# A change to a kernel

A Trainium2 kernel in raw Bass. Each change is traced through the code before it is run; then its result is given, and at the end why.

## The inputs

From the reference program:

~~~python
D_MODEL = 1024
BATCH = 1
SEQ = 512
DEPTH = 2
ATT_WIDTH = D_MODEL // 2
ATT_DIM = 64
ATT_HEADS = ATT_WIDTH // ATT_DIM
ATT_KV_HEADS = 2
KV_WIDTH = ATT_KV_HEADS * ATT_DIM
ROPE_DIM = ATT_DIM // 4
ROPE_THETA = 500000.0
CMP_BLOCK = 32
CMP_STRIDE = 16
SEL_BLOCK = 64
SEL_TOPK = 16
WINDOW = 512
Q_BLOCK = 128
FORCE_BONUS = 1.0e4
M_WIDTH = D_MODEL - ATT_WIDTH
M_HEADS = 4
M_DIM = M_WIDTH // M_HEADS
M_CHUNK = 64
M_CONV = 4
D_FF = ((8 * D_MODEL // 3 + 127) // 128) * 128
FFN_CONV = 3
RMS_EPS = 1e-6
IN_SIZES = (ATT_WIDTH, KV_WIDTH, KV_WIDTH, KV_WIDTH, KV_WIDTH, KV_WIDTH, KV_WIDTH,
            3 * ATT_HEADS, 2 * M_WIDTH, M_WIDTH, 2 * M_HEADS, M_WIDTH)
IN_COLS = sum(IN_SIZES)
kernel_name = 'hybrid_nsa_mlstm_convffn_adaln'
_drawn_inputs = setup_inputs
def setup_inputs(seed: int = 0) -> dict:
    key = jax.random.key(seed)
    ks = jax.random.split(key, 24)
    n = jax.random.normal
    L_ = DEPTH
    x = n(ks[0], (BATCH, SEQ, D_MODEL), jnp.float32)
    c = n(ks[1], (BATCH, D_MODEL), jnp.float32)
    offset = jax.random.randint(ks[2], (BATCH, 1), 0, 4096, dtype=jnp.int32)
    positions = offset + jnp.arange(SEQ, dtype=jnp.int32)[None, :]
    f_bias = jnp.linspace(3.0, 6.0, M_HEADS, dtype=jnp.float32)[None, :] + 0.1 * n(ks[3], (L_, M_HEADS))
    i_bias = 0.1 * n(ks[4], (L_, M_HEADS))
    return {
        'x': x,
        'c': c,
        'positions': positions,
        'norm1_g': 1.0 + 0.05 * n(ks[5], (L_, D_MODEL)),
        'norm2_g': 1.0 + 0.05 * n(ks[6], (L_, D_MODEL)),
        'ada_w': n(ks[7], (L_, D_MODEL, 6 * D_MODEL)) * (0.5 * D_MODEL ** -0.5),
        'ada_b': 0.02 * n(ks[8], (L_, 6 * D_MODEL)),
        'w_in': n(ks[9], (L_, D_MODEL, IN_COLS)) * D_MODEL ** -0.5,
        'cmp_pos': 0.1 * n(ks[10], (L_, 2, CMP_BLOCK, ATT_DIM)),
        'cmp_w1': n(ks[11], (L_, 2, CMP_BLOCK * ATT_DIM, ATT_DIM)) * (CMP_BLOCK * ATT_DIM) ** -0.5,
        'cmp_w2': n(ks[12], (L_, 2, ATT_DIM, ATT_DIM)) * ATT_DIM ** -0.5,
        'att_norm_g': 1.0 + 0.05 * n(ks[13], (L_, ATT_WIDTH)),
        'm_conv_w': n(ks[14], (L_, M_CONV, 2 * M_WIDTH)) * M_CONV ** -0.5,
        'm_conv_b': 0.02 * n(ks[15], (L_, 2 * M_WIDTH)),
        'm_gate_b': jnp.concatenate([i_bias, f_bias], axis=-1),
        'm_norm_g': 1.0 + 0.05 * n(ks[16], (L_, M_WIDTH)),
        'w_out': n(ks[17], (L_, D_MODEL, D_MODEL)) * D_MODEL ** -0.5,
        'ffn_up': n(ks[18], (L_, D_MODEL, 2 * D_FF)) * D_MODEL ** -0.5,
        'ffn_conv_w': n(ks[19], (L_, FFN_CONV, D_FF)) * FFN_CONV ** -0.5,
        'ffn_conv_b': 0.02 * n(ks[20], (L_, D_FF)),
        'ffn_down': n(ks[21], (L_, D_FF, D_MODEL)) * D_FF ** -0.5,
        'final_g': 1.0 + 0.05 * n(ks[22], (D_MODEL,)),
    }
def setup_inputs(seed=0):
    import zlib
    import numpy as np
    out = dict(_drawn_inputs(seed))
    spreads = {}
    factors = {'norm2_g': 2.8, 'att_norm_g': 3.295, 'm_conv_b': 8.0, 'm_norm_g': 3.756, 'ffn_conv_b': 8.0}
    for name, (base, spread) in spreads.items():
        noise = np.random.default_rng([zlib.crc32(name.encode()), seed]).standard_normal(out[name].shape)
        drawn = base * np.exp(spread * noise) if base else spread * noise
        out[name] = __import__('jax').numpy.asarray(drawn.astype(out[name].dtype))
    for name, factor in factors.items():
        out[name] = (out[name] * factor).astype(out[name].dtype)
    return out
~~~

## The kernel

This version passes the check below. Parts that the changes do not touch are left out, as marked.

~~~python
from contextlib import ExitStack
import numpy as np
import concourse.bass as bass
from concourse import mybir
dt = mybir.dt
F32, F32R, BF16 = dt.float32, dt.float32r, dt.bfloat16
ALU = mybir.AluOpType
ACT = mybir.ActivationFunctionType
AX = mybir.AxisListType
P = 128
D = 1024
T = 512
L = 2
KD = D // P
TT = T // P
F = 2816
KF = F // P
NH, DH, NG = 8, 64, 2
R = NH // NG
MH, MD = 4, 128
# ... lines 21 to 36 left out
U_QKV, U_MV, U_MO, U_MQK, U_OUT, U_UP, U_DOWN, UNITS = 0, 6, 8, 10, 14, 18, 40, 52
SLOT = 2048
RAW, HI = 3, 2
# ... lines 40 to 42 left out
DOWN_K = [(0, 8), (8, 15), (15, 22)]
CREDIT = 2
LOW = 32
PB = 6
# ... lines 47 to 66 left out
def slot_of(u):
    return (u + (u >= U_DOWN)) % RAW
def slot_need(u):
    before = [v for v in range(u) if slot_of(v) == slot_of(u)]
    return before[-1] + 1 if before else max(v for v in range(UNITS) if slot_of(v) == slot_of(u)) - UNITS + 1
def build(nc, x, c, positions, norm1_g, norm2_g, ada_w, ada_b, w_in, cmp_pos, cmp_w1, cmp_w2,
# ... lines 73 to 75 left out
    with ctx:
# ... lines 77 to 83 left out
        xT = place("xT", [P, KD, T])
        qm = place("qm", [P, NH, T], F32R, at=cursor[0])
        h_hi = place("h_hi", [P, KD, T], F32R)
# ... lines 87 to 89 left out
        h_lo = place("h_lo", [P, KD, T], F32R)
        raw_at = cursor[0]
        w_raw = place("w_raw", [P, RAW, SLOT])
        w_lo = place("w_lo", [P, RAW, SLOT], F32R, at=raw_at)
        w_hi = place("w_hi", [P, HI, SLOT], F32R)
        sq = place("sq", [P, T])
        diag = place("diag", [P, TT, P], at=cursor[0] - 4 * T)
        hm_at = cursor[0]
        hm = place("hm", [P, 3, T])
        asum = place("asum", [P, 2, T], at=hm_at)
        craw = [sq[:], hm[:, 2, :], late_craw[:, 0, :], late_craw[:, 1, :]]
        ident = place("ident", [P, P])
# ... lines 102 to 105 left out
        ones = place("ones", [P, P])
        eps = place("eps", [P, 1])
        ms = place("ms", [P, TT])
        root = place("root", [P, TT])
# ... lines 110 to 113 left out
        mod = place("mod", [P, 48])
# ... lines 115 to 153 left out
        late = mix.at
# ... lines 155 to 196 left out
        psum = ctx.enter_context(nc.psum_tensor("psum", [P, 8, T], F32))
        bank = [psum[:, i, :] for i in range(8)]
        def sem(name):
            return ctx.enter_context(nc.semaphore(name))
        s_w = [sem(f"s_w{i}") for i in range(RAW)]
        s_a = [sem(f"s_a{i}") for i in range(ARING)]
        s_e = [sem(f"s_e{i}") for i in range(EARLY)]
        s_n = [sem(f"s_n{i}") for i in range(2)]
        s_nused = sem("s_nused")
        s_asum, s_ag = sem("s_asum"), sem("s_ag")
        s_cw = sem("s_cw")
        s_x, s_par, s_pos, s_out = sem("s_x"), sem("s_par"), sem("s_pos"), sem("s_out")
        s_const, s_ang, s_sin = sem("s_const"), sem("s_ang"), sem("s_sin")
        s_prT, s_pall, s_cact, s_xT = sem("s_prT"), sem("s_pall"), sem("s_cact"), sem("s_xT")
# ... lines 211 to 219 stand in the diff
        s_vone = sem("s_vone")
        s_cv1, s_cv2, s_cv3 = sem("s_cv1"), sem("s_cv2"), sem("s_cv3")
        s_craw = sem("s_craw")
        s_rope = sem("s_rope")
        s_ift, s_ib, s_ln, s_rows, s_col, s_acol = (sem(n) for n in
                                                    ("s_ift", "s_ib", "s_ln", "s_rows", "s_col", "s_acol"))
        s_tp, s_thi, s_tev = sem("s_tp"), sem("s_thi"), sem("s_tev")
        s_hid, s_hids, s_cmp, s_cmpev = sem("s_hid"), sem("s_hids"), sem("s_cmp"), sem("s_cmpev")
        s_cS, s_csub, s_cexp, s_cT, s_cTev, s_cO, s_cev = (sem(n) for n in (
            "s_cS", "s_csub", "s_cexp", "s_cT", "s_cTev", "s_cO", "s_cev"))
        s_gat = sem("s_gat")
        s_S, s_nm, s_ST, s_exp, s_PV = (sem(n) for n in ("s_S", "s_nm", "s_ST", "s_exp", "s_PV"))
        s_nr, s_nrow = sem("s_nr"), sem("s_nrow")
        s_qm = sem("s_qm")
        s_gated, s_comb, s_asq = sem("s_gated"), sem("s_comb"), sem("s_asq")
        s_mS, s_mW, s_mWS = sem("s_mS"), sem("s_mW"), sem("s_mWS")
        s_mO, s_mev = sem("s_mO"), sem("s_mev")
        s_rt2, s_mixa, s_mixm = sem("s_rt2"), sem("s_mixa"), sem("s_mixm")
        s_mT, s_mhi, s_mlo = sem("s_mT"), sem("s_mhi"), sem("s_mlo")
        s_xu = sem("s_xu")
        s_y1, s_y2, s_z, s_fv, s_fhi, s_flo = (sem(n) for n in (
            "s_y1", "s_y2", "s_z", "s_fv", "s_fhi", "s_flo"))
        s_fin, s_yT, s_yev = sem("s_fin"), sem("s_yT"), sem("s_yev")
        block = ctx.enter_context(nc.Block())
        def pair(i):
            return bank[2 * i], bank[2 * i + 1]
# ... lines 246 to 256 left out
        def unit_used(eng, l, u):
            eng.wait_ge(s_used, l * UNITS + (u + 1 + CREDIT))
# ... lines 259 to 288 left out
        def _(sp):
# ... lines 290 to 297 left out
            def load(l, u, parts):
                parts = list(parts)
                sp.wait_ge(s_used, l * UNITS + slot_need(u) + CREDIT)
                for dst, src in parts:
                    sp.dma_start(dst, src).then_inc(s_w[slot_of(u)], 16)
# ... lines 303 to 361 left out
            for l in range(L):
# ... lines 363 to 391 left out
                for d in range(UNITS - U_DOWN):
# ... lines 393 to 401 left out
        def _(pool):
            g = nc.gpsimd
            g.memset(ident[:], 0.0)
# ... lines 405 to 407 left out
            g.memset(ones[:], 1.0)
            g.memset(cmask[:], 0.0)
            g.memset(eps[:], EPS)
            pool.drain()
            for m in (ident, identb):
# ... lines 413 to 418 left out
            g.affine_select(out=cmask[:], in_=cmask[:], compare_op=ALU.is_ge, fill=NEG, base=-(CB - 1),
                            pattern=[[P, TT], [-CS, NCP]], channel_multiplier=1)
            pool.drain().then_inc(s_const, 1)
            pool.drain().then_inc(s_flo, CREDIT)
            def low(l, u):
# ... lines 424 to 438 stand in the diff
                                w_hi[:, u % HI, 0:n].bitcast(F32), ALU.subtract).then_inc(s_lo, 1)
            def square(first, norm, c8):
                pool.wait_ge(s_xu, first + c8 + 1)
                if c8 == 0:
                    pool.wait_ge(s_ss, norm - 1)
                    g.tensor_tensor(hm[:, 2, :], xT[:, 0, :], xT[:, 0, :], ALU.mult)
                else:
                    g.tensor_tensor(sq[:], xT[:, c8, :], xT[:, c8, :], ALU.mult)
                    pool.drain()
                    g.tensor_tensor(hm[:, 2, :], hm[:, 2, :], sq[:], ALU.add)
                if c8 == KD - 3:
                    pool.drain().then_inc(s_sqa, 1)
                else:
                    pool.drain()
            low(0, 0)
# ... lines 454 to 460 stand in the diff
                for u in range(2, 15):
                    if u in (4, 5):
                        low_part(l, u, 4 * 288)
                    else:
                        low(l, u)
                unit_used(pool, l, U_OUT - 1)
                for b in range(2, NBLK):
                    g.tensor_tensor(block_q(qm, b), block_q(qk, b).bitcast(F32),
                                    ones[:, 0:1].unsqueeze(2).broadcast_to([P, R, P]), ALU.mult).then_inc(s_qm, 1)
                for b, (t, gr) in enumerate(BLOCKS):
                    pool.wait_ge(s_gated, l * NBLK + b + 1)
                    o3 = mixt[:, t, gr * R * DH:(gr + 1) * R * DH].rearrange("p (h d) -> p h d", h=R)
                    for br in range(2):
                        g.tensor_tensor(o3, o3, t12[:, b % 2, br], ALU.add)
# ... lines 475 to 479 left out
                    g.tensor_tensor(sqb[:], o3, o3, ALU.mult).then_inc(s_comb, 1)
                low(l, 15)
                for q in range(4):
                    for c8 in (2 * q, 2 * q + 1):
                        if c8 < KD - 2:
# ... lines 485 to 491 stand in the diff
                        .then_inc(s_flo, 1)
                for f in range(KF):
                    if f + 2 + U_UP < U_DOWN:
                        low(l, U_UP + 2 + f)
                    else:
                        d = f + 2 + U_UP - U_DOWN
                        k0, k1 = DOWN_K[d % 3]
                        low_part(l, U_DOWN + d, (k1 - k0) * 256)
                    hidden_low(l, f)
                for q in range(4):
                    for d in range(3 * q + 2, min(3 * q + 5, UNITS - U_DOWN)):
                        k0, k1 = DOWN_K[d % 3]
                        low_part(l, U_DOWN + d, (k1 - k0) * 256)
# ... lines 505 to 507 left out
                if l + 1 < L:
                    low(l + 1, 0)
        @block.scalar
        def _(act):
# ... lines 512 to 516 left out
            def rope_tables():
# ... lines 518 to 520 left out
                act.wait_ge(s_ang, 2)
                for i in range(2):
                    last = s.activation(cos[:, :, i, :], angn[:], ACT.Sin)
                last.then_inc(s_sin, 1)
                act.wait_ge(s_const, 1)
                s.activation(pick[:], ident[:, 0:MH], ACT.Copy)
# ... lines 527 to 539 stand in the diff
                r = slot_of(u)
                before = sum(slot_of(v) == r for v in range(u))
                per = sum(slot_of(v) == r for v in range(UNITS))
                act.wait_ge(s_w[r], l * (32 * per) + 32 * (before + 1))
                act.wait_ge(s_used, l * UNITS + u - 1 + CREDIT)
                s.activation(w_hi[:, u % HI, 0:n], w_raw[:, r, 0:n], ACT.Copy).then_inc(s_hi, 1)
            def width(u):
                if u in (4, 5):
                    return 4 * 288
                if u >= U_DOWN:
                    k0, k1 = DOWN_K[(u - U_DOWN) % 3]
# ... lines 551 to 564 stand in the diff
            for t in range(TT):
                s.activation(hm[:, 0:2, :].rearrange("p a b -> p (a b)"), xtok[:, t, :], ACT.Square,
                             accum_out=ms[:, t:t + 1])
                act.drain()
            s.activation(root[:], ms[:], ACT.Sqrt, bias=eps[:, 0:1], scale=1.0 / D).then_inc(s_rt, 1)
            act.wait_ge(s_pall, 1)
            s.activation(cact[:], par_all[:].rearrange("p a b -> p (a b)")[:, CROW:CROW + KD], ACT.Silu)\
                .then_inc(s_cact, 1)
            for c8 in range(KD):
                act.wait_ge(s_xT, c8 + 1)
                s.activation(xT[:, c8, :], bank[c8 % 6], ACT.Copy).then_inc(s_xu, 1)
            rope_tables()
            high(0, 0)
            for l in range(L):
# ... lines 579 to 581 left out
                def conv_first(c8):
                    s.activation(mqk[:, c8, :], bank[c8 % 4], ACT.Identity, bias=par[:, MB + c8:MB + c8 + 1],
                                 scale=par[:, MW + 3 * KD + c8:MW + 3 * KD + c8 + 1]).then_inc(s_cv1, 1)
# ... lines 585 to 587 left out
                def high_of(j, scale):
                    act.wait_ge(s_tp, l * NJ + (j - J_K + 4 if j >= J_K else j + 8) + 1)
                    b = T_BANK[(j - J_K + 4 if j >= J_K else j + 8) % 4]
                    s.activation(qk[:, j, :], bank[b], ACT.Copy, scale=scale).then_inc(s_thi, 1)
                def sigmoids():
                    for t in range(TT):
                        projected(act, l, 4, t)
                        s.activation(mixt[:, t, T:D], bank[t], ACT.Sigmoid).then_inc(s_moev, 1)
                    s.activation(gat[:], gif[:, :, 0:NGATE], ACT.Sigmoid).then_inc(s_gat, 1)
                def max_rows(b):
# ... lines 598 to 601 left out
                    for h in range(R):
                        last = s.activation(low_q(b)[DH:DH + 2 * R, h, :], rows, ACT.Copy,
                                            scale=own[DH:DH + 2 * R, h:h + 1])
                    last.then_inc(s_nrow, 1)
                for u in range(U_OUT):
# ... lines 607 to 620 left out
                    if u == 1:
                        for t in range(TT):
                            projected(act, l, 0, t)
                            s.activation(tok[:, 0:NH, t, :].rearrange("p h (s d) -> p h s d", s=2),
                                         bank[t].rearrange("p (h s d) -> p h s d", h=NH, s=1)
                                         .broadcast_to([P, NH, 2, DH]), ACT.Copy).then_inc(s_qev, 1)
# ... lines 627 to 646 left out
                    if u == U_MQK + 1:
# ... lines 648 to 652 left out
                        s.activation(fe[:], fe[:], ACT.Ln, bias=ones[0:MH, 0:1]).then_inc(s_ln, 1)
# ... lines 654 to 656 left out
                for z, (b, kb) in enumerate(STEPS):
# ... lines 658 to 668 left out
                    if z == NZ - 2:
# ... lines 670 to 672 left out
                        s.activation(acol[:, 1], cols[:, 1], ACT.Exp, scale=-1.0).then_inc(s_acol, 1)
                        act.drain()
                def mixer_high(c8):
                    act.wait_ge(s_mT, l * KD + c8 + 1)
                    s.activation(h_hi[:, c8, :], bank[c8 % 4], ACT.Copy,
                                 scale=par[:, MG + c8:MG + c8 + 1]).then_inc(s_mhi, 1)
                for h in range(MH + 1):
                    if h < MH:
                        for j in range(TT):
# ... lines 682 to 686 left out
                            s.activation(mw[:, z % 3, 0:n], mix_pair(z)[1][:, 0:n], ACT.Exp,
                                         bias=acol[:, 0, j, h:h + 1]).then_inc(s_mW, 1)
                    if h == 1:
                        act.wait_ge(s_asq, l * NBLK + NBLK)
                        s.activation(ssq2[:, :, 0:NH], ssq[:, :, 0:NH], ACT.Sqrt, bias=eps[:, 0:1],
                                     scale=1.0 / DH).then_inc(s_rt2, 1)
# ... lines 693 to 712 left out
                def hidden_step(l, f):
                    unit_used(act, l, U_UP + f)
                    a_ps = pair(f % 3)[0]
                    s.activation(fy[:, f % 2, :], a_ps, ACT.Identity, bias=par[:, FB + f:FB + f + 1],
                                 scale=par[:, FW + 2 * KF + f:FW + 2 * KF + f + 1]).then_inc(s_y1, 1)
# ... lines 718 to 736 left out
        def _(dve):
# ... lines 738 to 747 left out
            v.tensor_tensor(ang[:], posf[:].unsqueeze(2).broadcast_to([P, TT, HALF]),
                            invf[:].unsqueeze(1).broadcast_to([P, TT, HALF]), ALU.mult)
            dve.drain()
            MAGIC = 12582912.0
            v.tensor_scalar(angn[:], ang[:], float(1 / (2 * np.pi)), MAGIC, ALU.mult, ALU.add)
            dve.drain()
            v.tensor_scalar(angn[:], angn[:], MAGIC, None, ALU.subtract)
            for step in (C1, C2, C3):
                dve.drain()
                v.scalar_tensor_tensor(out=ang[:], in0=angn[:], scalar=-step, in1=ang[:], op0=ALU.mult, op1=ALU.add)
            dve.drain()
            v.tensor_scalar(angn[:], ang[:], float(np.pi / 2), None, ALU.add)
# ... lines 760 to 763 left out
            v.tensor_tensor(angn[:], angn[:], over[:], ALU.add)
# ... lines 765 to 769 left out
                last = v.tensor_copy(par_all[:, i, 0:tile_rows[i]], bank[7][:, i * P:i * P + tile_rows[i]])
            last.then_inc(s_pall, 1)
            dve.wait_ge(s_const, 1)
            v.tensor_reduce(out=branch[:], in_=ident[:, DH:DH + 2 * R].rearrange("p (h b) -> p b h", b=2),
                            axis=AX.X, op=ALU.add)
# ... lines 775 to 805 stand in the diff
            def x_update(l, gate, before=None):
                for q in range(4):
                    if before is not None:
                        before(q)
                    if q == 3:
                        dve.wait_ge(s_half, 2 * l + (1 if gate == 16 else 2))
                    else:
                        unit_used(dve, l, U_OUT + q if gate == 16 else U_DOWN + 3 * q + 2)
                    for e in range(2):
                        c8 = 2 * q + e
# ... lines 816 to 823 stand in the diff
                    k = j % 2 * (KD // 2) + kk
                    if k == 0:
                        last = v.tensor_scalar(acc, cols[:, kk, :], cact[:, k:k + 1], None, ALU.mult)
                    else:
                        last = v.scalar_tensor_tensor(out=acc if k < KD - 1 else asum0[:, j // 2 % 2, :],
                                                      in0=cols[:, kk, :], scalar=cact[:, k:k + 1], in1=acc,
                                                      op0=ALU.mult, op1=ALU.add)
# ... lines 831 to 836 left out
            def ada(unit):
                g, half = divmod(unit, 2)
                if half == 0:
                    dve.drain()
                    dve.wait_ge(s_ag, g - 1)
# ... lines 842 to 844 left out
                elif unit < AOUT:
# ... lines 846 to 850 left out
                for kk in range(KD // 2):
# ... lines 852 to 856 left out
                    else:
                        last = v.scalar_tensor_tensor(out=acc if k < KD - 1 else asum[:, g % 2, :], in0=cols[:, kk, :],
                                                      scalar=cact[:, k:k + 1], in1=acc, op0=ALU.mult, op1=ALU.add)
# ... lines 860 to 875 left out
            def modulation(n, c0, c1):
                dve.wait_ge(s_ag, n)
# ... lines 878 to 888 left out
            for j in range(2, EARLY):
                if j == EARLY - 1:
                    dve.wait_ge(s_ag, EARLY // 2 - 2)
# ... lines 892 to 894 left out
                if j == 2:
                    dve.wait_ge(s_xu, 3)
                early(j)
            for l in range(L):
# ... lines 899 to 909 left out
                for i in range(TT, 3 * TT):
                    group, t = i // TT, i % TT
                    projected(dve, l, group, t)
                    ps = bank[i % PB]
# ... lines 914 to 973 left out
                for h in range(NH):
                    dve.wait_ge(s_thi, l * (NJ - 4) + 4 + h + 1)
                    low = qk[DH:P, h, :]
                    v.scalar_tensor_tensor(out=low, in0=bank[T_BANK[h % 4]][DH:P, :], scalar=DH ** -0.5,
                                           in1=low.bitcast(F32), op0=ALU.mult, op1=ALU.subtract).then_inc(s_tev, 1)
# ... lines 979 to 1013 left out
                for t in range(TT):
                    v.tensor_tensor(csc[:, t], csc[:, t], cmx[:, t, :].unsqueeze(2).broadcast_to([P, NH, NCP]),
                                    ALU.subtract).then_inc(s_csub, 1)
# ... lines 1017 to 1055 left out
                def maxima(m):
# ... lines 1057 to 1059 left out
                    for i, e in enumerate(max_events(m)):
# ... lines 1061 to 1066 left out
                        v.tensor_reduce(out=out, in_=src, axis=AX.X, op=ALU.max, negate=True).then_inc(s_nm, 1)
                for m in range(WHOLE):
                    maxima(m)
                def gated(b):
                    t, gr = BLOCKS[b]
                    dve.wait_ge(s_PV, l * NZ + LAST[b] + 1)
                    ps = psum[:, 4:6, 0:R * (DH + 1)].rearrange("p b (h d) -> p b h d", h=R)
# ... lines 1074 to 1101 left out
                def mixer_low(c8):
                    dve.wait_ge(s_mhi, l * KD + c8 + 1)
                    v.scalar_tensor_tensor(out=h_lo[:, c8, :], in0=bank[c8 % 4],
                                           scalar=par[:, MG + c8:MG + c8 + 1], in1=h_hi[:, c8, :].bitcast(F32),
                                           op0=ALU.mult, op1=ALU.subtract).then_inc(s_mlo, 1)
                def head_out(h):
                    for e in range(2):
                        dve.wait_ge(s_mO, l * 8 + 2 * h + e + 1)
                        ps = bank[6 + e][:, 0:2 * (MD + 1)].rearrange("p (t d) -> p t d", t=2)
# ... lines 1111 to 1165 left out
                def hidden_step(l, f):
# ... lines 1167 to 1173 left out
                    v.scalar_tensor_tensor(out=y[:, 2:T], in0=a_ps[:, 0:T - 2],
                                           scalar=par[:, FW + f:FW + f + 1], in1=y[:, 2:T],
                                           op0=ALU.mult, op1=ALU.add).then_inc(s_y2, 1)
# ... lines 1177 to 1194 left out
            dve.wait_ge(s_rb, 2 * L + 1)
            for c8 in range(KD):
                if c8 >= 3:
                    dve.wait_ge(s_yT, c8 - 2)
                v.scalar_tensor_tensor(out=hm[:, c8 % 3, :], in0=xT[:, c8, :],
# ... lines 1200 to 1202 left out
        def _(pe):
# ... lines 1204 to 1207 left out
            for i in range(4):
                n = tile_rows[i]
                last = nc.tensor.transpose(bank[7][:, i * P:i * P + n], prow[0:n, i, :], ident[0:n, 0:n])
            last.then_inc(s_prT, 1)
            pe.wait_ge(s_x, 16 * TT)
            for c8 in range(KD):
                if c8 >= 6:
                    pe.wait_ge(s_xu, c8 - 5)
                for t in range(TT):
                    last = nc.tensor.transpose(bank[c8 % 6][:, t * P:(t + 1) * P],
                                               xtok[:, t, c8 * P:(c8 + 1) * P], ident[:])
                last.then_inc(s_xT, 1)
            def ada_sums(g, src=asum):
                pe.wait_ge(s_asum, g + 1)
                if g in (AUNITS // 2, AUNITS - 2):
                    pe.wait_ge(s_mod, 4 if g == AUNITS // 2 else 5)
                for i in range(4):
                    at = 4 * (g % (AUNITS // 2)) + i
# ... lines 1226 to 1245 stand in the diff
                      triT[:].unsqueeze(1).broadcast_to([P, TT, P]), start=True, stop=True)
            def three(ps, l_hi, l_lo, r_hi, r_lo, first, last):
                m(ps, l_hi, r_hi, start=first, stop=False)
                m(ps, l_hi, r_lo, start=False, stop=False)
                return m(ps, l_lo, r_hi, start=False, stop=last)
            def tile_free(l, group, t):
                if group < 3:
# ... lines 1253 to 1255 left out
                    elif b >= 0:
                        pe.wait_ge(s_qev, l * TT + b + 1)
                elif group == 3:
# ... lines 1259 to 1262 left out
            def token_unit(l, u, n, between=None):
                group = u // 2
                pe.wait_ge(s_lo, l * UNITS + u + 1)
                for kk in range(4):
# ... lines 1267 to 1269 left out
                    for t in range(TT):
                        if k == 0:
                            tile_free(l, group, t)
                        tile = slice(t * P, (t + 1) * P)
                        b = (group * TT + t) % PB if group < 3 else t
                        ps, hi = bank[b][:, 0:n], w_hi[:, u % HI, kk * n:(kk + 1) * n]
                        m(ps, h_hi[:, k, tile], hi, start=k == 0, stop=False)
                        m(ps, h_hi[:, k, tile], w_lo[:, slot_of(u), kk * n:(kk + 1) * n], start=False, stop=False)
                        if u >= 2:
                            last = m(ps, h_lo[:, k, tile], hi, start=False, stop=k == KD - 1)
                            if k == KD - 1 and t < TT - 1:
                                last.then_inc(s_proj, 1)
                    for t in range(TT if u < 2 else 0):
                        if t == 0:
                            pe.wait_ge(s_hlo, l * 2 * KD + k + 1)
                        last = m(bank[t][:, 0:n], h_lo[:, k, t * P:(t + 1) * P],
                                 w_hi[:, u % HI, kk * n:(kk + 1) * n], start=False, stop=k == KD - 1)
# ... lines 1287 to 1290 left out
                    if between is not None:
                        between(kk)
            def column_unit(u, banks, nk, rhs, first, last, ready=None, between=None):
                for kk in range(nk):
                    if ready is not None:
                        ready(kk)
                    for e in range(2):
                        at = kk * 256 + e * P
                        hi, lo = rhs(kk)
                        ins = three(banks[e], w_hi[:, u % HI, at:at + P], w_lo[:, slot_of(u), at:at + P], hi, lo,
                                    first and kk == 0, last and kk == nk - 1)
                    if kk == nk - 1:
                        ins.then_inc(s_used, 1)
                    if between is not None:
                        between(kk)
            def last_unit(u, banks, nk, rhs, first, n, spare):
                for e in range(2):
                    for kk in range(nk):
                        if e == 1 and kk == nk - 3:
                            sum_squares(n, (0,))
                        if e == 1 and kk == nk - 1:
                            sum_squares(n, (1,))
                        at = kk * 256 + e * P
                        hi, lo = rhs(kk)
# ... lines 1315 to 1323 stand in the diff
            def h_of(k):
                return h_hi[:, k, :], h_lo[:, k, :]
            spread(0)
            pe.wait_ge(s_cact, 1)
            for i in range(4):
# ... lines 1329 to 1334 left out
            last.then_inc(s_ag, 1)
# ... lines 1336 to 1339 left out
            for l in range(L):
# ... lines 1341 to 1349 left out
                def transpose_chunk(n):
# ... lines 1351 to 1353 left out
                    elif n in (1, 2):
                        pe.wait_ge(s_ib, l + 1)
                    elif n == 3:
# ... lines 1357 to 1419 left out
                def maxima(n):
# ... lines 1421 to 1423 left out
                    for i, e in enumerate(max_events(n)):
# ... lines 1425 to 1428 left out
                        if n < WHOLE:
                            ps = bank[6 + e % 2][:, 0:2 * keys].rearrange("p (b n) -> p b n", b=2)
# ... lines 1431 to 1433 left out
                        else:
                            ps = bank[6 + e % 2]
# ... lines 1436 to 1480 left out
                for i in range(4):
                    u = U_MQK + i
                    pe.wait_ge(s_lo, l * UNITS + u + 1)
# ... lines 1484 to 1489 left out
                def key_scores(z):
# ... lines 1491 to 1501 left out
                    for br in range(2):
                        ps = bank[2 * (z % 2) + br].rearrange("p (h q) -> p h q", h=R)
# ... lines 1504 to 1520 left out
                def sources(z):
# ... lines 1522 to 1530 left out
                    ps, bc = mix_pair(z)
# ... lines 1532 to 1572 left out
                def mixed_chunk(c8):
# ... lines 1574 to 1576 left out
                    for t in range(TT):
                        last = nc.tensor.transpose(bank[c8 % 4][:, t * P:(t + 1) * P],
                                                   mixt[:, t, c8 * P:(c8 + 1) * P], ident[:])
                    last.then_inc(s_mT, 1)
                pe.wait_ge(s_mixa, l + 1)
                for c8 in range(KD // 2):
                    mixed_chunk(c8)
                for q in range(4):
# ... lines 1585 to 1591 stand in the diff
                                mixed_chunk(c8)
                        pe.wait_ge(s_mlo, l * KD + kk + 1)
                    if q == 3:
                        last_unit(u, pair((q + 2) % 3), KD, h_of, True, 2 * l + 1, 2)
                    else:
                        column_unit(u, pair((q + 2) % 3), KD, h_of, True, True, mixed if q == 0 else None, beside_ada(u))
                def up(l, f):
                    pe.wait_ge(s_lo, l * UNITS + U_UP + f + 1)
                    pe.wait_ge(s_fv, l * KF + f - 2 + CREDIT)
                    for kk in range(KD):
                        if f == 0:
                            pe.wait_ge(s_hhi, l * 2 * KD + KD + kk + 1)
                            for e in range(2):
                                at = kk * 256 + e * P
                                ps = pair(f % 3)[e]
                                m(ps, w_hi[:, f % HI, at:at + P], h_hi[:, kk, :], start=kk == 0, stop=False)
                                m(ps, w_lo[:, f % RAW, at:at + P], h_hi[:, kk, :], start=False, stop=False)
                            pe.wait_ge(s_hlo, l * 2 * KD + KD + kk + 1)
                            for e in range(2):
                                at = kk * 256 + e * P
                                last = m(pair(f % 3)[e], w_hi[:, f % HI, at:at + P], h_lo[:, kk, :],
                                         start=False, stop=kk == KD - 1)
                        else:
                            for e in range(2):
                                at = kk * 256 + e * P
                                last = three(pair(f % 3)[e], w_hi[:, f % HI, at:at + P],
                                             w_lo[:, f % RAW, at:at + P], h_hi[:, kk, :], h_lo[:, kk, :],
# ... lines 1619 to 1624 left out
                for d in range(UNITS - U_DOWN):
                    if l == 0 and d in (1, 4, 7, 10):
                        ada_sums(AUNITS - 4 + (d - 1) // 3)
                    u, q = U_DOWN + d, d // 3
                    k0, k1 = DOWN_K[d % 3]
                    pe.wait_ge(s_lo, l * UNITS + u + 1)
                    if d % 3 == 0:
# ... lines 1632 to 1644 stand in the diff
            for c8 in range(KD):
                pe.wait_ge(s_fin, c8 + 1)
                if c8 >= 4:
                    pe.wait_ge(s_yev, c8 - 3)
                for t in range(TT):
                    last = nc.tensor.transpose(bank[c8 % 4][:, t * P:(t + 1) * P],
                                               hm[:, c8 % 3, t * P:(t + 1) * P], ident[:])
# ... lines 1652 to 1655 left out
def kernel(**inputs):
# ... lines 1657 to 1664 left out
    out = nc.dram_tensor("out", (1, T, D), F32, kind="ExternalOutput").ap()
# ... lines 1666 to 1668 left out
~~~

## The check

Each version is built for the chip and then run in the instruction-level simulator with its race detector on. The run must end, and the outputs must be finite and agree with the reference within bounds. A version can fail by a data race, a semaphore race, a deadlock, NaN or inf, wrong values, a read of memory that it has not written, or a refusal by the build. The simulator fills memory that was never written with NaN and refuses most reads of bytes that still belong to an earlier tile.

## Change 1, to the kernel above

~~~diff
--- before.py
+++ after.py
@@ -211,9 +211,8 @@
         s_hi, s_lo, s_used = sem("s_hi"), sem("s_lo"), sem("s_used")
         s_half = sem("s_half")
         s_aused, s_mod = sem("s_aused"), sem("s_mod")
-        s_sqa, s_ss, s_ms, s_rt, s_dg, s_rb = (sem(n) for n in (
-            "s_sqa", "s_ss", "s_ms", "s_rt", "s_dg", "s_rb"))
-        s_sql = sem("s_sql")
+        s_sqa, s_ss, s_rt, s_dg, s_rb = (sem(n) for n in ("s_sqa", "s_ss", "s_rt", "s_dg", "s_rb"))
+        s_sql, s_xh = sem("s_sql"), sem("s_xh")
         s_hm, s_hhi, s_hlo = sem("s_hm"), sem("s_hhi"), sem("s_hlo")
         s_proj = sem("s_proj")
         s_qev, s_pev, s_mvev, s_moev = (sem(n) for n in ("s_qev", "s_pev", "s_mvev", "s_moev"))
@@ -424,15 +423,6 @@
                 pool.wait_ge(s_hi, l * UNITS + u + 1)
                 g.tensor_tensor(w_lo[:, slot_of(u), :], w_raw[:, slot_of(u), :],
                                 w_hi[:, u % HI, :].bitcast(F32), ALU.subtract).then_inc(s_lo, 1)
-            def low_by_quarters(l, u):
-                pool.wait_ge(s_hi, l * UNITS + u + 1)
-                for i in range(4):
-                    at = slice(i * T, (i + 1) * T)
-                    last = g.tensor_tensor(w_lo[:, slot_of(u), at], w_raw[:, slot_of(u), at],
-                                           w_hi[:, u % HI, at].bitcast(F32), ALU.subtract)
-                    if i < 3:
-                        pool.drain()
-                last.then_inc(s_lo, 1)
             def low_part(l, u, n):
                 pool.wait_ge(s_hi, l * UNITS + u + 1)
                 g.tensor_tensor(w_lo[:, slot_of(u), 0:n], w_raw[:, slot_of(u), 0:n],
@@ -454,7 +444,7 @@
             for l in range(L):
                 if l:
                     pool.wait_ge(s_ss, 2 * l)
-                low_by_quarters(l, 1)
+                low(l, 1)
                 g.memset(v_sw[:, :, :, :, DH:DH + 1], 1.0)
                 g.memset(v_m[:, :, :, MD:MD + 1], 1.0)
                 pool.drain().then_inc(s_vone, 1)
@@ -485,7 +475,7 @@
                             square(KD + 2 * KD * l, 2 * l + 1, c8)
                     if q < 3:
                         low(l, 16 + q)
-                low_by_quarters(l, 19)
+                low(l, 19)
                 def hidden_low(l, f):
                     pool.wait_ge(s_fhi, l * KF + f + 1)
                     g.tensor_tensor(hid_lo[:, f, :], ft[:, f % 2, :], hid_hi[:, f, :].bitcast(F32), ALU.subtract)\
@@ -527,13 +517,18 @@
                 act.drain()
                 s.activation(pick[LOW:LOW + MH, :], ident[LOW:LOW + MH, LOW:LOW + MH], ACT.Copy)
             def last_squares(first, norm, late=None):
-                for i in range(2):
-                    act.wait_ge(s_xu, first + KD - 1 + i)
-                    if late is not None and i == 0:
-                        act.wait_ge(s_ag, late)
-                    if i == 0:
-                        act.wait_ge(s_ss, norm - 1)
-                    s.activation(hm[:, i, :], xT[:, KD - 2 + i, :], ACT.Square).then_inc(s_sql, 1)
+                act.wait_ge(s_xu, first + KD - 1)
+                if late is not None:
+                    act.wait_ge(s_ag, late)
+                act.wait_ge(s_ss, norm - 1)
+                s.activation(hm[:, 0, :], xT[:, KD - 2, :], ACT.Square).then_inc(s_sql, 1)
+                for a in range(2):
+                    part = slice(a * T // 2, (a + 1) * T // 2)
+                    if a == 0:
+                        act.wait_ge(s_xh, norm)
+                    else:
+                        act.wait_ge(s_xu, first + KD)
+                    s.activation(hm[:, 1, part], xT[:, KD - 1, part], ACT.Square).then_inc(s_sql, 1)
             def sqrt_table():
                 s.activation(tiny[:], eps[:], ACT.Sqrt)
             def high(l, u, n=SLOT):
@@ -551,14 +546,16 @@
                     return (k1 - k0) * 256
                 return SLOT
             def norm_root(norm):
-                act.wait_ge(s_ms, norm)
-                s.activation(root[:], ms[:], ACT.Sqrt, bias=eps[:, 0:1], scale=1.0 / D).then_inc(s_rt, 1)
+                act.wait_ge(s_ss, norm)
+                s.activation(root[:], bank[7][:, 0:TT], ACT.Sqrt, bias=eps[:, 0:1], scale=1.0 / D).then_inc(s_rt, 1)
             def norm_high(chunks, shift, l, u):
+                if chunks:
+                    high(l, u)
                 for c8 in range(KD):
-                    if c8 == 3:
+                    if c8 == 3 and not chunks:
                         high(l, u)
                     act.wait_ge(s_hm, chunks + c8 + 1)
-                    s.activation(h_hi[:, c8, :], hm[:, c8 % 3, :], ACT.Identity,
+                    s.activation(h_hi[:, c8, :], bank[4 + c8 % 2], ACT.Identity,
                                  bias=mod[:, shift + c8:shift + c8 + 1]).then_inc(s_hhi, 1)
             act.wait_ge(s_const, 1)
             act.wait_ge(s_x, 16 * TT)
@@ -775,31 +772,29 @@
             v.tensor_reduce(out=own[:], in_=ident[:, DH:DH + 2 * R].rearrange("p (h b) -> p h b", b=2),
                             axis=AX.X, op=ALU.add)
             def rstd(n):
-                if n:
-                    dve.wait_ge(s_ss, n)
-                    v.tensor_reduce(out=ms[:], in_=bank[7][:, 0:3 * TT].rearrange("p (s t) -> p t s", t=TT),
-                                    axis=AX.X, op=ALU.add).then_inc(s_ms, 1)
                 dve.wait_ge(s_rt, n + 1)
                 v.reciprocal(ms[:], root[:])
                 dve.drain()
-                v.tensor_tensor(diag[:], ident[:].unsqueeze(1).broadcast_to([P, TT, P]),
-                                ms[:].unsqueeze(2).broadcast_to([P, TT, P]), ALU.mult).then_inc(s_dg, 1)
+                for t in range(TT):
+                    v.tensor_scalar(diag[:, t, :], ident[:], ms[:, t:t + 1], None, ALU.mult).then_inc(s_dg, 1)
             def norm(l, n, chunks, which):
                 if n:
                     rstd(n)
+                else:
+                    dve.wait_ge(s_xu, KD)
                 dve.wait_ge(s_rb, n + 1)
                 shift = (0, 24)[which]
                 for c8 in range(KD + 1):
                     if c8 < KD:
-                        if c8 >= 3:
-                            dve.wait_ge(s_hlo, chunks + c8 - 2)
-                        v.scalar_tensor_tensor(out=hm[:, c8 % 3, :], in0=xT[:, c8, :],
+                        if c8 >= 2:
+                            dve.wait_ge(s_hlo, chunks + c8 - 1)
+                        v.scalar_tensor_tensor(out=bank[4 + c8 % 2], in0=xT[:, c8, :],
                                                scalar=am[:, which, c8:c8 + 1], in1=bank[7],
                                                op0=ALU.mult, op1=ALU.mult).then_inc(s_hm, 1)
                     if c8 >= 1:
                         b = c8 - 1
                         dve.wait_ge(s_hhi, chunks + b + 1)
-                        v.scalar_tensor_tensor(out=h_lo[:, b, :], in0=hm[:, b % 3, :],
+                        v.scalar_tensor_tensor(out=h_lo[:, b, :], in0=bank[4 + b % 2],
                                                scalar=mod[:, shift + b:shift + b + 1],
                                                in1=h_hi[:, b, :].bitcast(F32),
                                                op0=ALU.add, op1=ALU.subtract).then_inc(s_hlo, 1)
@@ -816,8 +811,14 @@
                         if c8 == KD - 1:
                             unit_used(dve, l, U_OUT + 3 if gate == 16 else UNITS - 1)
                         ps = (pair((q + 2) % 3) if gate == 16 else pair((q + 1) % 3))[e]
-                        v.scalar_tensor_tensor(out=xT[:, c8, :], in0=ps, scalar=mod[:, gate + c8:gate + c8 + 1],
-                                               in1=xT[:, c8, :], op0=ALU.mult, op1=ALU.add).then_inc(s_xu, 1)
+                        for a in range(2 if c8 == KD - 1 else 1):
+                            part = slice(a * T // 2, (a + 1) * T // 2) if c8 == KD - 1 else slice(0, T)
+                            last = v.scalar_tensor_tensor(out=xT[:, c8, part], in0=ps[:, part],
+                                                          scalar=mod[:, gate + c8:gate + c8 + 1],
+                                                          in1=xT[:, c8, part], op0=ALU.mult, op1=ALU.add)
+                            if c8 == KD - 1 and a == 0:
+                                last.then_inc(s_xh, 1)
+                        last.then_inc(s_xu, 1)
             def early(j):
                 cols, acc = a_early[j].rearrange("p (k n) -> p k n", k=KD // 2), bank[2]
                 for kk in range(KD // 2):
@@ -1226,20 +1227,24 @@
                     last = m(bank[6][:, at:at + 1], src[:, g % 2, i * P:(i + 1) * P], ones[:, 0:1],
                              start=True, stop=True)
                 last.then_inc(s_ag, 1)
-            def sum_squares(n, parts=(0, 1, 2)):
+            def sum_squares(n, parts):
                 for i in parts:
-                    if i:
-                        pe.wait_ge(s_sql, 2 * n - 2 + i)
-                    else:
-                        pe.wait_ge(s_sqa, n)
                     for t in range(TT):
-                        last = m(bank[7][:, i * TT + t:i * TT + t + 1], hm[:, (2, 0, 1)[i], t * P:(t + 1) * P],
-                                 ones[:, 0:1], start=True, stop=True)
+                        if i == 0 and t == 0:
+                            pe.wait_ge(s_sqa, n)
+                        elif i == 1 and t == 0:
+                            pe.wait_ge(s_sql, 3 * n - 2)
+                        elif i == 2 and t % 2 == 0:
+                            pe.wait_ge(s_sql, 3 * n - 1 + t // 2)
+                        last = m(bank[7][:, t:t + 1], hm[:, (2, 0, 1)[i], t * P:(t + 1) * P], ones[:, 0:1],
+                                 start=i == 0 and t == 0, stop=i == 2, skip_group_check=True)
                 if 2 in parts:
                     last.then_inc(s_ss, 1)
             def spread(n):
-                pe.wait_ge(s_dg, n + 1)
-                m(bank[7], ones[:], diag[:].rearrange("p t q -> p (t q)"), start=True, stop=True).then_inc(s_rb, 1)
+                for t in range(TT):
+                    pe.wait_ge(s_dg, TT * n + t + 1)
+                    last = m(bank[7][:, t * P:(t + 1) * P], ones[:], diag[:, t, :], start=True, stop=True)
+                last.then_inc(s_rb, 1)
             def keep_clock(n, b):
                 for _ in range(n):
                     m(bank[b].rearrange("p (a q) -> p a q", a=TT), identb[:],
@@ -1315,9 +1320,10 @@
                         ins = three(banks[e], w_hi[:, u % HI, at:at + P], w_lo[:, slot_of(u), at:at + P], hi, lo,
                                     first and kk == 0, kk == nk - 1)
                     ins.then_inc(s_used if e else s_half, 1)
-                keep_clock(6, spare)
+                pe.wait_ge(s_xu, KD * n + 6)
+                keep_clock(4, spare)
                 sum_squares(n, (2,))
-                keep_clock(6, spare)
+                keep_clock(3, spare)
                 spread(n)
                 if n < 2 * L:
                     keep_clock(6, spare)
@@ -1585,7 +1591,7 @@
                     u = U_OUT + q
                     pe.wait_ge(s_lo, l * UNITS + u + 1)
                     if q == 3:
-                        pe.wait_ge(s_xu, KD + 2 * KD * l + 6)
+                        pe.wait_ge(s_xu, KD + 2 * KD * l + 2)
                     def mixed(kk):
                         if kk == KD // 2:
                             for c8 in range(KD // 2, KD):
@@ -1632,13 +1638,13 @@
                         if q < 3:
                             pe.wait_ge(s_fv, l * KF + 20 + q + CREDIT)
                         else:
-                            pe.wait_ge(s_xu, 2 * KD + 2 * KD * l + 4)
+                            pe.wait_ge(s_xu, 2 * KD + 2 * KD * l + 2)
                     def made(kk):
                         pe.wait_ge(s_flo, l * KF + k0 + kk + 1 + CREDIT)
                     def hidden(kk):
                         return hid_hi[:, k0 + kk, :], hid_lo[:, k0 + kk, :]
                     if u == UNITS - 1:
-                        last_unit(u, pair((q + 1) % 3), k1 - k0, hidden, False, 2 * l + 2, 4)
+                        last_unit(u, pair((q + 1) % 3), k1 - k0, hidden, False, 2 * l + 2, 0)
                     else:
                         column_unit(u, pair((q + 1) % 3), k1 - k0, hidden, d % 3 == 0, d % 3 == 2,
                                     made if q == 0 else None)
~~~

### Trace

1. Inventory, in the diff's order.
- Semaphores: `s_ms` goes, `s_xh` comes.
- Pool: `low_by_quarters` goes; units 1 and 19 use `low`.
- ACT `last_squares`: chunk 7 in two halves, three `s_sql` increments per norm.
- ACT `norm_root` reads `bank[7][:, 0:TT]` after `s_ss`. `norm_high` reads banks 4 and 5, and `high` moves first when `chunks` is nonzero.
- DVE `rstd`: no reduce, four `diag` writes with four `s_dg` increments. `norm` scratch moves from `hm` to banks 4 and 5, with a new wait `s_xu, KD` for n=0. `x_update` halves chunk 7.
- PE: `sum_squares` accumulates in four columns; `spread` has four matmuls; `last_unit` gets a new `s_xu` wait and shorter clocks; the q=3 waits become +2; the down spare goes from 4 to 0.

2. Pool `low`. The quarters covered 4*512 = 2048 = `SLOT` elements, as one `low` does. One `s_lo` increment remains either way, and the removed drains separated only disjoint quarters. The `s_hi` wait stays.

3. `s_sql` counts. Norm n starts from 3(n-1). Part 1 waits 3n-2, the first increment. Part 2 waits 3n-1 at t=0 and 3n at t=2. For n=1: 1, 2, 3; for n=4: 10, 11, 12. Half a=0 covers columns 0..255, exactly t=0 and 1. ACT alone increments it.

4. `s_xh`. There is one increment per `x_update`, at c8=7, a=0, so value n at norm n. ACT then squares `xT[:, 7, 0:256]` while DVE writes 256..511: disjoint bytes. Half two waits `first + KD`, and `s_xu` still rises once per chunk, after a=1.

5. Can `hm` be overwritten while still read? `hm[:, 0]` and `hm[:, 1]` are rewritten after `s_ss, norm - 1`, so PE has read the old squares, and after `late` for the `asum` alias. Pool's `hm[:, 2]` has the same `s_ss` wait. `norm` no longer touches `hm`. The final writes to `hm` follow `s_rb, 2 * L + 1`, which PE issues after its last squares.

6. Accumulation in bank 7. Only i=0, t=0 has `start=True`. The Trainium skill's PSUM page says this clears the written bits of the whole 2 KiB bank over the quadrants written; the stationary `hm` slice has 128 columns, hence all quadrants. Columns 1..3 then have clear bits and overwrite; i=1 and i=2 add.
Does another start in bank 7 come between? Part 0 runs at e=1, kk=nk-3 (5 for nk=8, 4 for nk=7), part 1 at kk=nk-1, part 2 after the spare clocks. The unit's matmuls go to banks 4/5 or 2/3, the clocks to 2 or 0, `ada_sums` to bank 6. None enters bank 7, so the sums hold. Squares sum to the same quantity the removed reduce gave.

7. `norm_root` takes `s_ss` = n, on the last matmul. PE's next write to bank 7 is `spread`, which waits `TT * n + 1` of `s_dg`; that needs `s_rt` n+1, hence ACT's read is complete. No PE/ACT collision in bank 7. Root's previous reader, the reciprocal, was before the earlier `s_dg`.

8. `s_dg`: four per norm, n from 0; waits 4n+1..4n+4. Reciprocal to `ms` is followed by `dve.drain()` before the scalar operand reads. `diag` aliases `sq`, as `at=cursor[0] - 4 * T`. Pool's last use of `sq` precedes `s_sqa`, which precedes `s_ss`. The next Pool write to it waits an `s_xu` that DVE gives after `s_rb`. In `spread`, PE reads slice t while DVE writes t+1: different bytes.

9. Banks 4/5 in `norm`. c8=0 writes 4, c8=1 writes 5, then `s_hhi` 1 lets DVE read 4 while ACT may read 5. c8=2 waits `s_hlo` 1, issued in the previous trip, and writes 4. c8=7 waits 6 and writes 5; the trip c8=8 reads 5 only, after `s_hhi` 8. ACT and DVE always stand in opposite banks, and no wait names a later instruction of its own queue.
Legality: each DVE operation has one PSUM tensor input (bank 7, or bank 4/5 with `h_hi` in SBUF), and the write to PSUM is fp32.

10. Who held banks 4/5 before? At n=0 the transposes `bank[c8 % 6]` did, read by ACT; `dve.wait_ge(s_xu, KD)` covers that. After out, q=3 used pair 2 and DVE itself read it. After down, pair 2 was q=1, also read by DVE; the old spare 4 would have met the new scratch, and it is now 0. Lines 1336 to 1339 are left out, so a clock bank there cannot be checked.
Who takes them next? Token group 1 starts at bank (4+0)%6 = 4, after units 0 and 1, which wait `s_hlo` through k=7. `up` f=2 follows f=0, which waits all eight `s_hlo`. DVE and ACT are out by then.

11. Loosened q=3 waits. Out q=3 reuses pair 2 from q=0: chunks 0,1, so +2. Down q=3 uses pair 1, likewise q=0's. Spare 2 in out belongs to q=2's pair 1 and spare 0 in down to q=2's pair 0: +6 covers both. The wait `KD * n + 6` gives KD+2KD*l+6 for n=2l+1 and 2KD+2KD*l+6 for n=2l+2. Enough. Chunk 5's update depends on `U_OUT + 2` or `U_DOWN + 8`, already behind PE in its queue.

12. Can part 0 or 1 block PE forever? Part 0 needs Pool chunk 5, hence `s_xu` +6. Part 1 needs chunk 6, gated by `s_half` at the end of e=0, earlier on PE. Part 2 needs chunk 7, gated by the last `s_used`, also already issued. No cycle.

13. `high` before the first `s_hm` wait. The calls are left out; units 1 and 19 fit Pool's order. Unit 19 needs units to 17 used and its slot 1 freed by unit 16. Unit 1 of layer 1 needs `s_used` 52+0+2 = 54, all of layer 0, and slot 1 freed by unit 51: all before the norm. SP's unseen order might matter only if it waited on a norm chunk; nothing printed shows that.

14. Forecast: the printed lines close. The riskiest access is the DVE/ACT scratch in banks 4/5, closed by `s_hlo, chunks + c8 - 1`, the `s_xu, KD` wait and spare 0. The residue is the left-out clock and load lines.

Verdict before the run: it passes the check (chance of passing: 84 in 100).

### Result

The version passed the check. It also gave the right result on a Trainium2 chip.

## Why change 1 passed

A near version failed with a data race:

~~~text
PsumBankConflict: PSUM bank conflict (core 0): DVE WRITE(psum) and the earlier Activation READ(psum) both use PSUM bank 4, partitions 0-31, and nothing orders them: the earlier instruction is Activation instruction #25 and engine DVE is only synchronized with Activation instructions through #23.
Prior Instruction I-1235 : ACT Activation wait:S[s_xT]>=5 out=[dt.float32@xT_49_set+2048:[[4096, 128], [1, 512]]] in=[dt.float32@psum_set+2048:[[4096, 128], [1, 512]], 0, 1, 0] func=ActivationFunctionType.Copy  update:S[s_xu]++1
[cut]
~~~

From that version to this one:

~~~diff
--- before.py
+++ after.py
@@ -781,4 +781,6 @@
                 if n:
                     rstd(n)
+                else:
+                    dve.wait_ge(s_xu, KD)
                 dve.wait_ge(s_rb, n + 1)
                 shift = (0, 24)[which]
~~~

The change moves the norm's scratch from `hm` to PSUM: `out=bank[4 + c8 % 2]`. In the first norm those banks may still hold transposed inputs, which ACT reads with `s.activation(xT[:, c8, :], bank[c8 % 6], ACT.Copy)`: c8=4 in bank 4, c8=5 in bank 5. `dve.wait_ge(s_rb, n + 1)` does not cover those reads. `spread(0)` hangs on `diag`, hence on the early root, which ACT issues before these copies. The last printed wait that ties DVE to them is `dve.wait_ge(s_xu, 3)`, met by c8=2.

The near version lacks `else: dve.wait_ge(s_xu, KD)`. Its message names ACT #25, with `S[s_xT]>=5` and input at `psum_set+2048`: 2048/512 is bank 4, so c8=4. DVE was synchronized through #23, two copies earlier, which is c8=2. The cut message does not print the DVE writer; it is likely the norm's first product, c8=0. With the wait, all eight copies are complete.

The deciding rule, in the message and the Trainium skill's PSUM page alike, is that two engines must be ordered per bank and quadrant. Later trips are held by `dve.wait_ge(s_hlo, chunks + c8 - 1)` and the `s_hhi` wait, which keep ACT and DVE in opposite banks. The version also gave the right result on the chip; the near version on a chip is not run.

The trace in hindsight. The forecast was right. Step 10 decided it: it named the transposes' copies as the earlier holders of banks 4 and 5 and closed them with `dve.wait_ge(s_xu, KD)`; step 14 listed that wait among the closing lines. Step 9's alternation holds: c8=2 waits for `s_hlo` 1 and c8=7 for 6. Steps 10, 13 and 14 left doubts on lines not printed, the clock banks after the first `spread` and the load order; the simulator pass shows no conflict or deadlock from them in that check, and the chip gave the right result in its run.

To carry over. When scratch moves from SBUF into PSUM banks, list the last reader of each bank before the first iteration, start-up code included, and find the wait that covers that very read; a wait on an earlier copy or on another chain does not order it.
